# A change to a kernel

A Trainium2 kernel in raw Bass. Each change is traced through the code before it is run; then its result is given, and at the end why.

## The inputs

From the reference program:

~~~python
D_MODEL = 1024
BATCH = 1
SEQ = 1024
DEPTH = 1
DEC_BATCH = 1
DEC_SEQ = 64
PAST_LEN = 256
CHUNK = 64
Q_BLOCK = 128
RET_HEADS = 4
RET_DK = 128
RET_DV = 256
MLA_HEADS = 8
Q_LORA = 512
KV_LORA = 256
NOPE_DIM = 128
ROPE_DIM = 64
V_DIM = 128
D_FF = ((8 * D_MODEL // 3 + 255) // 256) * 256
ROPE_BASE = 10000.0
EPS = 1e-6
RET_QK_W = RET_HEADS * RET_DK
RET_V_W = RET_HEADS * RET_DV
MLA_Q_W = MLA_HEADS * (NOPE_DIM + ROPE_DIM)
MLA_KV_W = MLA_HEADS * (NOPE_DIM + V_DIM)
MLA_V_W = MLA_HEADS * V_DIM
IN_W = 2 * RET_QK_W + 2 * RET_V_W + Q_LORA + KV_LORA + ROPE_DIM + 2 * D_MODEL
kernel_name = "retnet_mla_parallel_gated_stream_step"
_drawn_inputs = setup_inputs
def setup_inputs(seed: int = 0) -> dict:
    key = jax.random.key(seed)
    ks = jax.random.split(key, 24)
    f32 = jnp.float32
    def w(k, shape, fan_in):
        return jax.random.normal(k, shape, f32) * fan_in ** -0.5
    def gain(k, shape):
        return 1.0 + 0.02 * jax.random.normal(k, shape, f32)
    return {
        "x_prompt": jax.random.normal(ks[0], (BATCH, SEQ, D_MODEL), f32),
        "x_sample": jax.random.normal(ks[1], (DEC_BATCH, DEC_SEQ, D_MODEL), f32),
        "cache_ckv": jax.random.normal(ks[2], (DEPTH, DEC_BATCH, PAST_LEN, KV_LORA), f32),
        "cache_kpe": jax.random.normal(ks[3], (DEPTH, DEC_BATCH, PAST_LEN, ROPE_DIM), f32),
        "state_ret": 0.5 * jax.random.normal(ks[4], (DEPTH, DEC_BATCH, RET_HEADS, RET_DK, RET_DV), f32),
        "norm_mix_w": gain(ks[5], (DEPTH, D_MODEL)),
        "w_in": w(ks[6], (DEPTH, D_MODEL, IN_W), D_MODEL),
        "q_norm_w": gain(ks[7], (DEPTH, Q_LORA)),
        "w_uq": w(ks[8], (DEPTH, Q_LORA, MLA_Q_W), Q_LORA),
        "kv_norm_w": gain(ks[9], (DEPTH, KV_LORA)),
        "w_ukv": w(ks[10], (DEPTH, KV_LORA, MLA_KV_W), KV_LORA),
        "ret_gn_w": gain(ks[11], (DEPTH, RET_V_W)),
        "w_ret_o": w(ks[12], (DEPTH, RET_V_W, D_MODEL), RET_V_W),
        "w_mla_o": w(ks[13], (DEPTH, MLA_V_W, D_MODEL), MLA_V_W),
        "w_out": w(ks[14], (DEPTH, D_MODEL, D_MODEL), D_MODEL),
        "norm_ffn_w": gain(ks[15], (DEPTH, D_MODEL)),
        "w_gate_up": w(ks[16], (DEPTH, D_MODEL, 2 * D_FF), D_MODEL),
        "w_down": w(ks[17], (DEPTH, D_FF, D_MODEL), D_FF),
        "norm_final_w": gain(ks[18], (D_MODEL,)),
    }
def setup_inputs(seed=0):
    import zlib
    import numpy as np
    out = dict(_drawn_inputs(seed))
    spreads = {}
    factors = {'q_norm_w': 8.0,
     'kv_norm_w': 2.734,
     'ret_gn_w': 8.0,
     'norm_ffn_w': 4.03,
     'norm_final_w': 8.358,
     'cache_ckv': 2.794,
     'cache_kpe': 3.891}
    for name, (base, spread) in spreads.items():
        noise = np.random.default_rng([zlib.crc32(name.encode()), seed]).standard_normal(out[name].shape)
        drawn = base * np.exp(spread * noise) if base else spread * noise
        out[name] = __import__('jax').numpy.asarray(drawn.astype(out[name].dtype))
    for name, factor in factors.items():
        out[name] = (out[name] * factor).astype(out[name].dtype)
    return out
~~~

## The kernel

This version passes the check below. Parts that the changes do not touch are left out, as marked.

~~~python
from contextlib import ExitStack
import concourse.bass as bass
from concourse import mybir
F32 = mybir.dt.float32
F32R = mybir.dt.float32r
ALU = mybir.AluOpType
ACT = mybir.ActivationFunctionType
AX = mybir.AxisListType
P = 128
D_MODEL = 1024
SEQ = 1024
DEC = 64
# ... lines 13 to 24 left out
WIDE = 384
FT = D_FF // P
FFN_GROUPS = ((0, 4), (4, 6), (10, 6), (16, 6))
HALF = TOK // 2
QUARTER = HALF // 2
UP_PAIRS = FT
FIN_CHUNKS = ((0, 448), (448, 832), (832, 1088))
X_OPENS, Y_OPENS, Z_OPENS = 0, 1, 3
# ... lines 33 to 42 stand in the diff
LOADED = STEPS * MIX_OUT
PIECES = 16
U = TOK * 4
A_ORDER = (0, 1, 4, 5, 6, 2, 3)
CQ_AT, CKV_AT, KPE_AT = {0: 0, 1: 1, 5: 2, 6: 3}, {2: 0, 3: 1}, 4
SQUARE_OF = {1: 0, 3: 1, 5: 1, 6: 0}
# ... lines 49 to 59 left out
OCTET_ITEMS = ((I_OCT, 1), (I_OCT + 8, 2), (I_OCT + 24, 2), (I_OCT + 9, 2), (I_OCT + 25, 2), (I_OCT + 40, 1))
I_FFN = I_OCT + 8 * OCTETS
# ... lines 62 to 71 left out
        at = divmod(i, 9)
# ... lines 73 to 142 left out
def build(nc, a, o):
    with ExitStack() as ctx:
        base = (nc.sbuf_base + 63) // 64 * 64
        def at(name, offset, shape, dt=F32):
# ... lines 147 to 153 left out
        TMP = 24576
# ... lines 155 to 186 left out
        x_inv = at("x_inv", TMP + 3 * 4 * WIDE, [TOK])
# ... lines 188 to 230 left out
        S_AT = (26, 0, 12)
        s_raw = [region(f"s_raw{i}", S_AT[i], [4, HALF]) for i in range(3)]
# ... lines 233 to 289 left out
        ps = ctx.enter_context(nc.psum_tensor("ps", [P, 8, 512], F32))
# ... lines 291 to 294 left out
        gate_spill = nc.dram_tensor("gate_spill", (2, 8, P, TOK), F32, kind="Internal").ap()
        s_x, s_ym, s_yg = [nc.dram_tensor(f"s_{name}", (STEPS, P, 4, HALF), F32, kind="Internal").ap()
                                for name in ("x", "ym", "yg")]
        yr_spill = nc.dram_tensor("yr_spill", (8, P, TOK), F32, kind="Internal").ap()
# ... lines 299 to 303 left out
        consts_in = sem("consts_in")
# ... lines 305 to 368 left out
        s_in = [sem(f"s_in{i}") for i in range(3)]
# ... lines 370 to 375 left out
        oct_done = sem("oct_done")
        o_copy = sem("o_copy")
        o_read = sem("o_read")
# ... lines 379 to 382 left out
        c_scaled = sem("c_scaled")
        c_act = sem("c_act")
        c_out = [sem(f"c_out{q}") for q in range(4)]
        m_gated = sem("m_gated")
# ... lines 387 to 389 left out
        sm_out, SY_OUT = x_in[0:STEPS], 48 + 32
        h_out, H_OUT = c_out, 64
# ... lines 392 to 413 left out
        s_high = sem("s_high")
# ... lines 415 to 500 left out
        def tail_of(c):
            return (0, HALF) if c in (C11, C12) else (HALF, TOK)
        def tile_of(c, p):
            return p if c in (C21, C11) else p + 4
        def acc(c, p):
            c0, c1 = tail_of(c)
# ... lines 507 to 514 stand in the diff
            return 8 * turn_of(o) + (4 if c in (C12, C21) else 0) + p + 1
        def wait_final(engine, o, c, p):
            engine.wait_ge(final_p if c in (C11, C12) else final_v, final_at(o, c, p))
        def m_sum_at(o, name, p):
            if o == GATE_RET:
                return 4 * p + ("S1", "S2", "S3", "S4").index(name) + 1
# ... lines 521 to 527 stand in the diff
            i = 2 * piece_group(o, c) + p // 2
            engine.wait_ge(piece_in[i], PIECE_BASE[i] + 16 * (PIECE_OCTETS.index(o) + 1))
        def operand_turn(o, n):
            s, p = divmod(n, 4)
            if p not in (1, 2) or (o, s) == (MIX_OUT, STEPS - 1):
                return None
            return STEPS * o + s + 1, p - 1
        def operand_raw(j, part_of):
            tiles = slice(2 * part_of, 2 * part_of + 2)
            if j < LOADED:
# ... lines 538 to 544 stand in the diff
                return raw0[:, first:last, :, :]
            return hg[:, first:last, 0:4 * P].rearrange("p i (k c) -> p i k c", c=P)
        def raw_row(pair, i):
            return raw0[:, i, :, :] if pair % 2 == 0 else hg[:, i, 0:4 * P].rearrange("p (k c) -> p k c", c=P)
        def quarters(ap):
            return ap.rearrange("p (h c) -> p h c", h=2)
        def bank_pair(name, pair):
            b = {"X": 6 * (pair % 2), "Y": 2, "Z": 4}[name]
            return ps[:, b:b + 2, 0:QUARTER]
        def acc_tiles(c, tiles):
            c0, c1 = tail_of(c)
            first = tile_of(c, 0)
            return hg[:, first + tiles.start:first + tiles.stop, c0:c1]
# ... lines 558 to 590 left out
        def _(sp):
# ... lines 592 to 643 left out
            def job_load(job):
# ... lines 645 to 652 left out
                first, step = OCTET_ITEMS[o]
# ... lines 654 to 698 left out
            def row_load(j, half):
                o, s = divmod(j, STEPS)
                if j >= ROWS:
                    sp.wait_ge(ot_low, 4 * (j - ROWS) + 2 * half + 2)
                first, step = OCTET_ITEMS[o]
                dst = t_rows[j % ROWS][:, 2 * half:2 * half + 2, :]
                if s in SUM_PLACE:
# ... lines 706 to 712 stand in the diff
            def operand_load(j):
# ... lines 714 to 739 stand in the diff
                    src = a["x"][:, tile:tile + 2, c0:c1]
                else:
                    source = {GATE_RET: yr_spill, BRANCH_RET: gate_spill[0], BRANCH_MLA: gate_spill[1]}[o]
                    src = source[tile:tile + 2, :, c0:c1].rearrange("n p c -> p n c")
                sp.dma_start(dst, src).then_inc(piece_in[2 * piece_group(o, c) + half], 16)
            def first_loads(c):
# ... lines 746 to 749 left out
                elif c == 6:
                    sp.wait_ge(prep_out, 16 * STEPS * 8)
# ... lines 752 to 760 left out
            def octet_transfers(o, n):
                s, p = divmod(n, 4)
                j = STEPS * o + s
                if o == GATE_RET and n == 0:
                    sp.wait_ge(z_done, 9 * RH)
                    sp.wait_ge(u_done, 9 * RH)
                if o < OCTETS:
                    if p == 0 and j + 2 < LOADED:
                        operand_load(j + 2)
                    if p in (0, 2) and j + ROWS < STEPS * OCTETS:
                        row_load(j + ROWS, p // 2)
                    if o == GATE_RET and n == 1:
                        for b in range(2):
                            sp.wait_ge(zt_out[b], 32 * 18)
                    for octet, c, at in ((GATE_RET, C11, 1), (GATE_RET, C12, 9), (GATE_RET, C22, 13), (GATE_RET, C21, 17),
                                         (BRANCH_RET, C12, 1), (BRANCH_RET, C22, 5), (BRANCH_RET, C21, 9),
# ... lines 777 to 789 stand in the diff
                g = UNITS * o + n
                late, m = divmod(g - 3, UNITS)
                if late in (GATE_A, GATE_B) and m // 4 in RESULT_OF and m % 2:
                    result_store(late, RESULT_OF[m // 4], m % 4 // 2)
                late, m = divmod(g - 1, UNITS)
                if late == MIX_OUT and m // 4 in RESULT_OF and m % 2:
                    residual_store(RESULT_OF[m // 4], m % 4 // 2)
                late, m = divmod(g - 5, UNITS)
                if late == GATE_RET and m // 4 in (1, 4, 5) and m % 2:
                    operand_store({1: 0, 4: 1, 5: 6}[m // 4], m % 4 // 2)
                if o == GATE_A and n in (14, 22):
                    for s in (2, 3, 4, 5):
                        operand_store(s, n // 16)
            def result_store(o, c, half):
                tile, (c0, c1) = tile_of(c, 2 * half), tail_of(c)
                sp.wait_ge(c_act, 16 * o + 4 * c + 2 * half + 2)
                sp.dma_start(gate_spill[o - GATE_A, tile:tile + 2, :, c0:c1].rearrange("n p c -> p n c"),
                             acc_tiles(c, slice(2 * half, 2 * half + 2))).then_inc(c_out[c], 16)
            def residual_store(c, half):
                tile, (c0, c1) = tile_of(c, 2 * half), tail_of(c)
                sp.wait_ge(o_read, read_at(MIX_OUT, RESULT_STEP[c], 2 * half + 1))
                sp.dma_start(h_spill[tile:tile + 2, :, c0:c1].rearrange("n p c -> p n c"),
                             piece_tiles[piece_group(MIX_OUT, c)][:, 2 * half:2 * half + 2, :]).then_inc(h_out[c], 16)
            def operand_store(s, half):
                c = {0: C11, 1: C12, 6: C22, 2: C11, 3: C21, 4: C12, 5: C22}[s]
                if s in (0, 1, 6):
                    wait_final(sp, GATE_RET, c, 2 * half + 1)
                else:
                    sp.wait_ge(m_sum, m_sum_at(GATE_RET, {2: "S2", 3: "S1", 4: "S4", 5: "S3"}[s], 2 * half + 1))
                tiles = slice(2 * half, 2 * half + 2)
# ... lines 820 to 963 left out
        def _(pe):
# ... lines 965 to 993 left out
            def token_sums(bank, src):
                for a in range(TILES):
                    L = P if a < TILES - 1 else DEC
# ... lines 997 to 1156 left out
            for h in range(RH):
                b = h % 2
                for s in retention_steps(h):
# ... lines 1160 to 1165 left out
                    L = c1 - c0
# ... lines 1167 to 1202 left out
            def octet_unit(o, s, p):
                n, j = UNITS * o + 4 * s + p, STEPS * o + s
                opens = s in OPENING_STEPS
                pe.wait_ge(ot_low, n + 1)
                if s == 0 and o:
                    pe.wait_ge(o_read, read_at(o - 1, STEPS - 1, p))
                elif s == 0:
# ... lines 1210 to 1212 left out
                    elif p == 1:
                        pe.wait_ge(zt_copy, 9 * RH)
                        pe.wait_ge(kd_copy, 9 * RH)
                    elif p == 2:
# ... lines 1217 to 1226 stand in the diff
                    for k in range(4):
                        if p == 0 and half == 0 and k % 2 == 0:
                            pe.wait_ge(so_low, 2 * j + k // 2 + 1)
                        last = product(ps[:, 2 * p + half, 0:QUARTER], th[:, k, :], tl[:, k, :],
                                       s_hi[j % 3][:, k, cols], s_lo[j % 3][:, k, cols], k == 0 and opens, k == 3, not opens)
                last.then_inc(oct_done, 1)
            def square_sums(i):
                first = NORM_COLUMN + 10 * (i >= 8) + (5 if i // 4 in (C21, C22) else 0)
                pe.wait_ge(sq_done, i + 1)
                for a in range(5):
                    L = P if a < 4 else HALF - 4 * P
# ... lines 1238 to 1240 left out
            def norm_rows(upper):
# ... lines 1242 to 1244 left out
                for bank, c0, c1 in ((6, 0, 2 * P), (7, 2 * P, 4 * P), (7, 4 * P, HALF)):
                    L = min(P, c1 - c0)
# ... lines 1247 to 1252 left out
            for o in range(OCTETS):
                for s in range(STEPS):
# ... lines 1255 to 1264 left out
            def seven_products(pair):
                for j in FIRST_ORDER if pair == 0 else range(7):
# ... lines 1267 to 1270 left out
                    if pair == 0 and j in (X_OPENS, Y_OPENS, Z_OPENS):
                        pe.wait_ge(o_read, read_at(MIX_OUT, STEPS - 1, {X_OPENS: 0, Y_OPENS: 1, Z_OPENS: 2}[j]))
# ... lines 1273 to 1284 left out
                    for half in range(2):
                        cols = slice(QUARTER * half, QUARTER * (half + 1))
                        for k in range(4):
                            wh, wl = (th[:, k, :], tl[:, k, :]) if i is None else (th[:, i, k, :], tl[:, i, k, :])
                            last = product(out[:, half, :], wh, wl, sx_hi[j][:, k, cols], sx_lo[j][:, k, cols],
                                           k == 0 and j in (X_OPENS, Y_OPENS, Z_OPENS), k == 3,
                                           j not in (X_OPENS, Y_OPENS, Z_OPENS))
# ... lines 1292 to 1298 stand in the diff
                        norm_rows(5 - j)
            for pair in range(UP_PAIRS):
                seven_products(pair)
# ... lines 1302 to 1339 left out
        def _(act):
# ... lines 1341 to 1352 left out
            def x_squares(tiles):
                for t in tiles:
                    if t > 2:
                        act.wait_ge(summed, t - 2)
                    dst = square[t % 2] if t else x_sum
                    nc.scalar.activation(dst[:, :], xt[:, t, :], ACT.Square).then_inc(squared, 1)
            def latent(j, groups=range(NG)):
                for g in groups:
# ... lines 1361 to 1367 left out
                    dst = {0: q_sum, 2: kv_sum}[j] if j in (0, 2) else square[SQUARE_OF[j]]
# ... lines 1369 to 1417 left out
            def projection(h, kind, g):
# ... lines 1419 to 1426 left out
                elif kind == "V":
                    full = 4 if g < 2 else 2
                    dst = v_hi[b][:, 4 * g:4 * g + full, :]
                    src = ps[:, bank, 0:full * P].rearrange("p (t e) -> p t e", t=full)
                    ins = nc.scalar.activation(dst, src, ACT.Copy)
                    if g == 2:
                        ins = nc.scalar.activation(v_hi[b][0:DEC, 10, :], ps[0:DEC, bank, 256:384], ACT.Copy)
# ... lines 1434 to 1468 left out
            def prep_gains(q):
                act.wait_ge(prep_in, 32 * q + 32)
                for i in range(2):
                    t = q + 4 * i
                    nc.scalar.activation(prep_tile[i][:, :], prep_tile[i][:, :], ACT.Copy,
                                         scale=gains[:, G_MIX + t:G_MIX + t + 1]).then_inc(prep_gain, 1)
            def weights_octet(u):
                o, m = divmod(u, UNITS)
# ... lines 1477 to 1479 left out
                else:
                    act.wait_ge(oct_done, u - 3)
                j = STEPS * o + s
                act.wait_ge(row_in[j % ROWS][p // 2], 16 * (j // ROWS + 1))
                nc.scalar.activation(t_hi[u % 4][:, :, :].rearrange("p k c -> p (k c)"), t_rows[j % ROWS][:, p, :],
                                     ACT.Copy).then_inc(ot_high, 1)
            def operand_octet(j, part_of):
                if j < LOADED:
                    act.wait_ge(s_in[j % 3], 16 * (j // 3 + 1))
                else:
# ... lines 1490 to 1496 stand in the diff
                  .then_inc(so_high, 1)
            shared_key()
            latent(6)
# ... lines 1500 to 1508 left out
            for head in range(MH):
                for s in attention_steps(head):
# ... lines 1511 to 1527 left out
                    elif s[0] == "T":
                        _, nk, nq = keys_of(tile)
                        q0 = P * (tile % 2) if tile < 8 else P
                        for i, (k0, nb) in enumerate(t_blocks(tile)):
# ... lines 1532 to 1538 left out
                            ins = nc.scalar.activation(pt_hi[:, k0:k0 + full, q0:q0 + nq], src, ACT.Copy)
                            if tile == 8:
                                ins = nc.scalar.activation(pt_hi[0:DEC, 2, q0:q0 + nq],
# ... lines 1542 to 1552 left out
            for h in range(RH):
                for s in retention_steps(h):
# ... lines 1555 to 1559 left out
                    L = P if c < 8 else DEC
# ... lines 1561 to 1578 left out
                    elif s[0] == "Z":
# ... lines 1580 to 1582 left out
                        for j in range(2):
                            ins = nc.scalar.activation(zt[n % 2][:, j, 0:L], ps[:, 2, j * P:j * P + L], ACT.Copy,
                                                       scale=gains[:, G_GN + 2 * h + j:G_GN + 2 * h + j + 1])
                        ins.then_inc(zt_copy, 1)
            def weights_high(pair, step):
                before = 7 * (pair - 1)
                if step == "A":
                    act.wait_ge(pair_in[pair % 2], 32 * (pair // 2 + 1))
                    if pair:
                        act.wait_ge(q_done, before + 2)
                    else:
                        act.wait_ge(oct_done, UNITS * MIX_OUT + 20)
                    dst, src = t01_hi[:, :, :, :], raw_rows(pair, 0, 2)
                elif step == "B":
                    act.wait_ge(tw_sum, 4 * pair + 3)
                    if pair:
                        act.wait_ge(q_done, before + (3 if pair > 1 else 4))
                    dst, src = t2_hi[:, :, :], raw_row(pair, 0)
                elif step == "C":
                    act.wait_ge(tw_sum, 4 * pair + 2)
                    if pair:
                        act.wait_ge(q_done, before + 6)
                    else:
                        act.wait_ge(oct_done, UNITS * OCTETS - 2)
                    dst, src = t35_hi[:, :, :, :], raw_rows(pair, 2, 4)
                elif step == "D3":
                    if pair:
                        act.wait_ge(q_done, before + (5 if pair > 1 else 6))
                    else:
                        act.wait_ge(oct_done, UNITS * OCTETS - 3)
                    dst, src = t64_hi[:, 1, :, :], t3_row[:, :, :]
                else:
                    act.wait_ge(tw_sum, 4 * pair + 4)
                    if pair:
# ... lines 1617 to 1642 stand in the diff
                act.wait_ge(o_read, read_at(MIX_OUT, RESULT_STEP[c], p))
                if i >= 4:
                    act.wait_ge(sq_read, i - 3)
                nc.scalar.activation(sq[i % 4][:, :], piece(MIX_OUT, c, p), ACT.Square).then_inc(sq_done, 1)
            def norm_row_copy(upper):
                act.wait_ge(stat_done, STAT_FFN + 1 + upper)
                first = HALF * upper
                for bank, c0, c1 in ((6, 0, 2 * P), (7, 2 * P, HALF)):
                    ins = nc.scalar.activation(res_inv[:, first + c0:first + c1], ps[:, bank, 0:c1 - c0], ACT.Copy)
                ins.then_inc(root_done, 1)
            def residual_gain(c, p):
                t = tile_of(c, p)
                act.wait_ge(o_read, read_at(MIX_OUT, RESULT_STEP[c], p))
                if c == C22:
                    act.wait_ge(so_low, 2 * (STEPS * OCTETS - 1) + p // 2 + 1)
                else:
                    act.wait_ge(m_sum, m_sum_at(BRANCH_MLA, "S4" if c == C12 else "S3", p))
                nc.scalar.activation(acc(c, p), piece(MIX_OUT, c, p), ACT.Copy, scale=gains[:, G_F + t:G_F + t + 1])\
                  .then_inc(h_gain, 1)
            def operand_high(j, src, blocks=slice(0, 4)):
                nc.scalar.activation(sx_hi[j][:, blocks, :], src, ACT.Copy).then_inc(s_high, 1)
            for o in range(OCTETS):
                for n in range(UNITS):
                    g = UNITS * o + n
                    s, p = divmod(n, 4)
                    if g + 3 < UNITS * OCTETS:
# ... lines 1669 to 1672 left out
                    late, m = divmod(g - 2, UNITS)
                    if late in (GATE_RET, GATE_A, GATE_B) and m // 4 in RESULT_OF:
                        gate_function(late, RESULT_OF[m // 4], m % 4)
                    if late == MIX_OUT and m // 4 in RESULT_OF:
# ... lines 1677 to 1679 left out
                    if o == MIX_OUT and 14 <= n < 18:
                        residual_gain(C11, n - 14)
                    if o == MIX_OUT and 15 <= n < 19:
                        act.wait_ge(h_gain, n - 14)
                        operand_high(0, acc(C11, n - 15), n - 15)
                    if o == MIX_OUT and n == 21:
                        weights_high(0, "A")
                    if o == MIX_OUT and n in (23, 24):
                        tiles = slice(2 * (n - 23), 2 * (n - 22))
# ... lines 1689 to 1696 stand in the diff
            residual_gain(C21, 3)
            act.wait_ge(s_sum_p, 3)
            act.wait_ge(ot_low, UNITS * OCTETS)
            operand_high(3, acc_tiles(C21, slice(0, 2)), slice(0, 2))
            for p in (2, 3):
                act.wait_ge(s_sum_p, 2 * p + 1)
                operand_high(3, acc(C21, p), p)
            def part(dst, pair, name):
                nc.scalar.activation(quarters(dst[:, :]), bank_pair(name, pair), ACT.Copy).then_inc(x_part, 1)
            def gated_high(pair, half):
# ... lines 1707 to 1711 left out
                nc.scalar.activation(y_ring[half][:, 0, :], y_full32[half][:, :], ACT.Copy).then_inc(y_high, 1)
            def down_high(d):
                m = FFN_GROUPS[d // 8][1]
                act.wait_ge(d_stage_in[d % 2], 16 * (d // 2 + 1))
                nc.scalar.activation(down_weights(d)[0], d_stage[d % 2][:, 0:m, :], ACT.Copy).then_inc(dw_high, 1)
# ... lines 1717 to 1811 left out
        def _(dve):
# ... lines 1813 to 1879 left out
            def rows(first, col):
                for g in range(NG):
                    for a in range(3 * g, 3 * g + 3):
                        ins = nc.vector.tensor_scalar(diag[:, a * P:(a + 1) * P], eye[:, :], col[:, a:a + 1], None, ALU.mult)
# ... lines 1884 to 1936 left out
            def projection(h, kind, g):
# ... lines 1938 to 1958 left out
                elif kind == "V":
                    full = 4 if g < 2 else 2
                    ins = low(v_lo[b][:, 4 * g:4 * g + full, :],
                              ps[:, bank, 0:full * P].rearrange("p (t e) -> p t e", t=full),
                              v_hi[b][:, 4 * g:4 * g + full, :])
                    if g == 2:
                        ins = low(v_lo[b][0:DEC, 10, :], ps[0:DEC, bank, 256:384], v_hi[b][0:DEC, 10, :])
# ... lines 1966 to 1979 left out
            def ret_projection(h, kind, g):
# ... lines 1981 to 1990 left out
                else:
                    L = P if g < 8 else DEC
# ... lines 1993 to 2020 left out
            for head in range(MH):
                for s in attention_steps(head):
# ... lines 2023 to 2046 left out
                    elif s[0] == "T":
# ... lines 2048 to 2050 left out
                        for i, (k0, nb) in enumerate(t_blocks(tile)):
# ... lines 2052 to 2055 left out
                            ins = low(pt_lo[:, k0:k0 + full, q0:q0 + nq], src, pt_hi[:, k0:k0 + full, q0:q0 + nq])
                            if tile == 8:
                                ins = low(pt_lo[0:DEC, 2, q0:q0 + nq], ps[0:DEC, 4 + t % 2, 2 * P:2 * P + nq],
# ... lines 2059 to 2070 left out
            for h in range(RH):
                nc.vector.tensor_scalar(z_col[:, h, :], x_col[:, :], dcol[:, h, 0:1], None, ALU.mult)
                nc.vector.tensor_scalar(kd_col[:, h, 0:8], x_col[:, 0:8], dcol[:, h, 1:2], None, ALU.mult)
                ins = nc.vector.tensor_scalar(kd_col[:, h, 8:9], x_col[:, 8:9], dcol[:, h, 2:3], None, ALU.mult)
            ins.then_inc(set_up, 1)
            for h in range(RH):
                gamma = 1.0 - 2.0 ** (-5.0 - h)
                for s in retention_steps(h):
# ... lines 2079 to 2083 left out
                    L = P if c < 8 else DEC
# ... lines 2085 to 2090 left out
                    elif s[0] == "B":
                        state = s_prompt[h % 2] if c < 8 else s_sample[h % 2]
                        dve.wait_ge(u_done, n + 1)
                        nc.vector.scalar_tensor_tensor(state[:, :], state[:, :], gamma ** L, ps[:, 4, 0:DV],
                                                       ALU.mult, ALU.add).then_inc(state_f, 1)
# ... lines 2096 to 2101 left out
                    elif s[0] == "N":
# ... lines 2103 to 2105 left out
                        nc.vector.tensor_scalar(zn[n % 2][0:L, :], zs[n % 2][0:L, :], mv[0:L, n % 2, 0:1],
                                                rstd[0:L, n % 2, :], ALU.subtract, ALU.mult).then_inc(z_norm, 1)
            for part_of in range(2):
                operand_octet_low(0, part_of)
            def weights_low(pair, step):
                dve.wait_ge(tw_high, 5 * pair + 1 + ("A", "B", "C", "D3", "D4").index(step))
                if step == "A":
                    ins = low(t01_lo[:, :, :, :], raw_rows(pair, 0, 2), t01_hi[:, :, :, :])
                elif step == "B":
                    ins = low(t2_lo[:, :, :], raw_row(pair, 0), t2_hi[:, :, :])
                elif step == "C":
                    if pair == 0:
                        dve.wait_ge(oct_done, UNITS * OCTETS - 1)
                    ins = low(t35_lo[:, :, :, :], raw_rows(pair, 2, 4), t35_hi[:, :, :, :])
                elif step == "D3":
                    if pair == 0:
                        dve.wait_ge(oct_done, UNITS * OCTETS)
                    ins = low(t64_lo[:, 1, :, :], t3_row[:, :, :], t64_hi[:, 1, :, :])
# ... lines 2124 to 2176 stand in the diff
                if o == GATE_RET:
                    dve.wait_ge(c_act, 4 * c + p + 1)
# ... lines 2179 to 2185 stand in the diff
                low(sx_lo[j][:, blocks, :], src, sx_hi[j][:, blocks, :]).then_inc(s_low, 1)
            def fourth_sum(p):
                dve.wait_ge(s_sum_p, 2 * p + 2)
                dve.wait_ge(s_low, A12_AT)
                nc.vector.tensor_tensor(acc(C12, p), acc(C12, p), acc(C11, p), ALU.subtract).then_inc(s_sum_v, 1)
            for o in range(OCTETS):
                for n in range(UNITS):
                    g = UNITS * o + n
                    s, p = divmod(n, 4)
# ... lines 2195 to 2201 stand in the diff
                    ahead = operand_turn(o, n)
                    if ahead:
                        operand_octet_low(*ahead)
                    late, m = divmod(g - 3, UNITS)
                    if late == GATE_RET and m >= 20:
                        features_final(late, RESULT_OF[m // 4], m % 4)
                    if o == MIX_OUT and n == 7:
                        dve.wait_ge(oct_done, UNITS * o + 8)
                        nc.vector.memset(ps[:, 7, NORM_COLUMN:NORM_COLUMN + 20], 0.0).then_inc(set_up, 1)
                    if o == MIX_OUT and 16 <= n < 20:
                        operand_low(0, n - 15, acc(C11, n - 16), n - 16)
                    if o == MIX_OUT and n == 22:
                        weights_low(0, "A")
                    if o == MIX_OUT and n in (24, 25):
                        tiles = slice(2 * (n - 24), 2 * (n - 23))
                        dve.wait_ge(h_out[C12], H_OUT + 32)
# ... lines 2218 to 2227 stand in the diff
            operand_low(3, S1_AT - 2, acc_tiles(C21, slice(0, 2)), slice(0, 2))
            for p in (2, 3):
                dve.wait_ge(s_sum_p, 2 * p + 2)
                operand_low(3, S1_AT - 3 + p, acc(C21, p), p)
            for tiles in (slice(0, 2), slice(2, 4)):
                operand_low(2, S2_AT - 2 + tiles.stop // 2, acc_tiles(C11, tiles), tiles)
# ... lines 2234 to 2243 left out
            def gate_scaled(pair):
                dve.wait_ge(y_full, pair + 1)
                nc.vector.tensor_tensor(c11[:, :], c11[:, :], res_inv[:, 0:HALF], ALU.mult).then_inc(c11_scaled, 1)
            for pair in range(UP_PAIRS):
                n = pair + 1
                more = n < UP_PAIRS
                if pair == 0:
                    dve.wait_ge(oct_done, UNITS * OCTETS)
                    dve.wait_ge(sq_read, 16)
                    nc.vector.tensor_scalar(norm_var, ps[:, 7, NORM_COLUMN:NORM_COLUMN + 10], 1.0 / D_MODEL, EPS,
                                            ALU.mult, ALU.add).then_inc(var_done, 1)
                    dve.wait_ge(var_done, 4)
                    nc.vector.scalar_tensor_tensor(norm_var, ps[:, 7, NORM_COLUMN + 10:NORM_COLUMN + 20], 1.0 / D_MODEL, norm_var,
                                                   ALU.mult, ALU.add).then_inc(var_done, 1)
# ... lines 2258 to 2370 left out
        def _(pool):
# ... lines 2372 to 2396 left out
            def fill(what, h, kind, g):
                key = (what, h, kind, g)
                if key in rot_index and (what == "R" or h == 0):
                    c0, c1 = GROUPS[g]
                    total = {"R": rot_total, "Q": rq[h % 2], "K": rk[h % 2]}[kind]
                    dst = total[:, 0:c1 - c0] if kind == "R" else total[:, c0:c1]
# ... lines 2403 to 2456 left out
            for h in range(RH):
# ... lines 2458 to 2460 left out
                for s in retention_steps(h):
                    if s[0] == "F":
                        fill(*s[1:])
                    elif s[0] == "B":
                        n = 9 * h + s[1]
                        L = P if s[1] < 8 else DEC
                        pool.wait_ge(z_stat, n + 1)
                        nc.gpsimd.tensor_scalar(veps[0:L, n % 2, :], mv[0:L, n % 2, 1:2], EPS, None, ALU.add)\
# ... lines 2469 to 2476 left out
            def weight_sums(pair, step):
                b11, b21, b12, b22 = (raw_row(pair, i) for i in range(4))
                if step == 0:
# ... lines 2480 to 2491 left out
            def features_final(o, c, p):
                if o == GATE_RET:
                    pool.wait_ge(c_act, 4 * c + p + 1)
# ... lines 2495 to 2504 stand in the diff
                    wait_final(pool, GATE_RET, C21, p)
                    nc.gpsimd.tensor_tensor(bm(C21, p), bm(C21, p), bm(C22, p), ALU.add).then_inc(m_sum, 1)
                elif name == "S2":
                    pool.wait_ge(sm_out[0], SY_OUT)
                    pool.wait_ge(m_sum, m_sum_at(GATE_RET, "S1", p))
                    nc.gpsimd.tensor_tensor(bm(C11, p), bm(C21, p), bm(C11, p), ALU.subtract).then_inc(m_sum, 1)
                elif name == "S3":
                    pool.wait_ge(sm_out[6], SY_OUT)
                    pool.wait_ge(m_sum, m_sum_at(GATE_RET, "S2", p))
                    nc.gpsimd.tensor_tensor(bm(C22, p), bm(C22, p), bm(C11, p), ALU.subtract).then_inc(m_sum, 1)
                else:
                    pool.wait_ge(sm_out[1], SY_OUT)
                    nc.gpsimd.tensor_tensor(bm(C12, p), bm(C12, p), bm(C11, p), ALU.subtract).then_inc(m_sum, 1)
            def merged_sums(name, p):
                if name == "S1":
                    wait_final(pool, BRANCH_MLA, C21, p)
                    nc.gpsimd.tensor_tensor(bm(C21, p), acc(C21, p), acc(C22, p), ALU.add).then_inc(m_sum, 1)
                elif name == "S2":
                    pool.wait_ge(m_sum, m_sum_at(BRANCH_MLA, "S1", p))
                    nc.gpsimd.tensor_tensor(bm(C22, p), bm(C21, p), acc(C11, p), ALU.subtract).then_inc(m_sum, 1)
                elif name == "S4":
                    pool.wait_ge(m_sum, m_sum_at(BRANCH_MLA, "S2", p))
                    nc.gpsimd.tensor_tensor(bm(C12, p), acc(C12, p), bm(C22, p), ALU.subtract).then_inc(m_sum, 1)
                else:
                    nc.gpsimd.tensor_tensor(bm(C11, p), acc(C11, p), acc(C21, p), ALU.subtract).then_inc(m_sum, 1)
            def up_sums(name, p):
                if name == "S1":
                    pool.wait_ge(h_gain, 4 * C21 + p + 1)
                    nc.gpsimd.tensor_tensor(acc(C21, p), acc(C21, p), acc(C22, p), ALU.add).then_inc(s_sum_p, 1)
# ... lines 2534 to 2542 left out
            for o in range(OCTETS):
                for n in range(UNITS):
                    g = UNITS * o + n
                    late, m = divmod(g - 3, UNITS)
# ... lines 2547 to 2550 left out
                    late, m = divmod(g - 2, UNITS)
# ... lines 2552 to 2571 left out
            for upper in range(2):
                for piece_of in range(5):
                    L = P if piece_of < 4 else HALF - 4 * P
                    c0 = HALF * upper + P * piece_of
                    k = 5 * upper + piece_of
                    ins = nc.gpsimd.tensor_scalar(diag_f[0:L, c0:c0 + L], eye[0:L, 0:L], norm_inv[0:L, k:k + 1],
# ... lines 2578 to 2591 left out
def kernel(**inputs):
# ... lines 2593 to 2639 left out
    for first, tiles in FFN_GROUPS:
# ... lines 2641 to 2680 left out
    ins = {k: nc.dram_tensor(f"in_{k}", v.shape, F32, kind="ExternalInput").ap() for k, v in arrays.items()}
# ... lines 2682 to 2694 left out
~~~

## The check

Each version is built for the chip and then run in the instruction-level simulator with its race detector on. The run must end, and the outputs must be finite and agree with the reference within bounds. A version can fail by a data race, a semaphore race, a deadlock, NaN or inf, wrong values, a read of memory that it has not written, or a refusal by the build. The simulator fills memory that was never written with NaN and refuses most reads of bytes that still belong to an earlier tile. The race detector takes semaphore waits and drains, with what follows from them, as order. Queue order serves between TensorE's matmuls and transposes, except in the row-tile case below; on another engine it does not order a compute instruction's write after an earlier compute instruction's read, whatever the distance. It also counts as data races, when nothing orders them, two engines on one PSUM bank and 32-partition quadrant, reads included; two matmuls from different row tiles of one tiling mode into one bank and quadrant; and two Pool instructions in which different Q7 cores both read or both write the same 16 partitions, the cores being counted from each operand's start partition. A wait on an engine's compute instruction covers its earlier compute instructions. Most reads of SBUF or PSUM bytes last written under another tensor's name are refused, padding included.

## Change 1, to the kernel above

~~~diff
--- before.py
+++ after.py
@@ -33,10 +33,11 @@
 FIRST_ORDER = (0, 1, 3, 2, 5, 4, 6)
 OCTETS, STEPS, UNITS = 6, 7, 28
 GATE_RET, GATE_A, GATE_B, BRANCH_RET, BRANCH_MLA, MIX_OUT = range(OCTETS)
-OPENING_STEPS = (0, 2, 5)
+OPENING_STEPS = (0, 1, 5)
 ROWS = 3
 SUM_PLACE = {2: 0, 6: 1, 3: 2, 5: 3}
 JOBS = OCTETS * 4 * 2
+QUADRANT_OPERAND = {0: 1, 1: 0, 6: 6}
 C11, C12, C22, C21 = range(4)
 RESULT_STEP = (1, 4, 5, 6)
 RESULT_OF = {1: C11, 4: C12, 5: C22, 6: C21}
@@ -507,8 +508,22 @@
             return hg[:, tile_of(c, p), c0:c1]
         def bm(c, p):
             return bm_tiles[c][:, p, :]
+        def copy_at(o, s, p):
+            return 12 * o + 4 * (0, None, 1, 2)[s] + p + 1
         def read_at(o, s, p):
-            return 24 * o + 4 * (s - 1) + p + 1
+            return 16 * o + 4 * (s - 1 if o == MIX_OUT else (1, 4, 5, 6).index(s)) + p + 1
+        def wait_read(engine, o, s, p):
+            if s == 0 or s in (2, 3) and o < MIX_OUT:
+                engine.wait_ge(o_copy, copy_at(o, s, p))
+            else:
+                engine.wait_ge(o_read, read_at(o, s, p))
+        def wait_scaled(engine, o, c, p):
+            if c == C12:
+                engine.wait_ge(o_read, read_at(o, RESULT_STEP[c], p))
+            elif o in (GATE_RET, GATE_A, GATE_B):
+                engine.wait_ge(c_scaled, 12 * o + 4 * (C11, C22, C21).index(c) + p + 1)
+            else:
+                engine.wait_ge(m_gated, 12 * (o - BRANCH_RET) + 4 * (C11, C22, C21).index(c) + p + 1)
         def turn_of(o):
             return 0 if o == GATE_RET else 1
         def final_at(o, c, p):
@@ -521,7 +536,7 @@
             return 16 + {"S1": 2 * p, "S2": 2 * p + 1, "S4": 8 + p, "S3": 12 + p}[name] + 1
         PIECE_OCTETS = (GATE_RET, BRANCH_RET, BRANCH_MLA, MIX_OUT)
         def piece_group(o, c):
-            return {C12: 0, C22: 1, C21: 2, C11: 3}[c] if o == MIX_OUT else c
+            return {C11: 0, C21: 1, C22: 2, C12: 3}[c] if o == MIX_OUT else c
         def piece(o, c, p):
             return piece_tiles[piece_group(o, c)][:, p, :]
         def wait_piece(engine, o, c, p):
@@ -538,7 +553,7 @@
                 return s_raw[j % 3][:, tiles, :]
             s = j % STEPS
             if s in (0, 1, 6):
-                return acc_tiles({0: C11, 1: C12, 6: C22}[s], tiles)
+                return acc_tiles({0: C12, 1: C11, 6: C22}[s], tiles)
             return bm_tiles[{2: C22, 3: C21, 4: C12, 5: C11}[s]][:, tiles, :]
         def raw_rows(pair, first, last):
             if pair % 2 == 0:
@@ -706,7 +721,7 @@
                     src = t_sums[o, 2 * half:2 * half + 2, :, SUM_PLACE[s], :].rearrange("n p c -> p n c")
                 else:
                     first += step * ((4 if s == 4 else 0) + 2 * half)
-                    k = 0 if s == 0 else 4
+                    k = 0 if s == 1 else 4
                     src = W[first:first + 2 * step:step].rearrange("n p k c -> p n k c")[:, :, k:k + 4, :]
                     dst = dst.rearrange("p n (k c) -> p n k c", c=P)
                 sp.dma_start(dst, src).then_inc(row_in[j % ROWS][half], 16)
@@ -714,26 +729,21 @@
                 o, s = divmod(j, STEPS)
                 if j > 2:
                     sp.wait_ge(oct_done, 4 * (j - 2))
+                place = QUADRANT_OPERAND.get(s, s)
                 if o == BRANCH_RET:
-                    sp.wait_ge(sm_out[s], SY_OUT)
+                    sp.wait_ge(sm_out[place], SY_OUT)
                 source = (s_x, s_x, s_x, s_yg, s_ym)[o]
-                sp.dma_start(s_raw[j % 3][:, :, :], source[s]).then_inc(s_in[j % 3], 16)
+                sp.dma_start(s_raw[j % 3][:, :, :], source[place]).then_inc(s_in[j % 3], 16)
             def piece_load(o, c, half):
                 before, p = piece_group(o, c), 2 * half + 1
                 if o == BRANCH_RET:
                     wait_final(sp, GATE_RET, before, p)
                     sp.wait_ge(c_out[c], 32)
                 elif o == BRANCH_MLA:
-                    if c == C11:
-                        sp.wait_ge(o_read, read_at(BRANCH_RET, 1, p))
-                    else:
-                        sp.wait_ge(m_gated, 4 * (c - 1) + p + 1)
+                    wait_scaled(sp, BRANCH_RET, c, p)
                     sp.wait_ge(c_out[c], 64)
                 elif o == MIX_OUT:
-                    if before == C11:
-                        sp.wait_ge(o_read, read_at(BRANCH_MLA, 1, p))
-                    else:
-                        sp.wait_ge(m_gated, 12 + 4 * (before - 1) + p + 1)
+                    wait_scaled(sp, BRANCH_MLA, before, p)
                 tile, (c0, c1) = tile_of(c, 2 * half), tail_of(c)
                 dst = piece_tiles[piece_group(o, c)][:, 2 * half:2 * half + 2, :]
                 if o == MIX_OUT:
@@ -777,13 +787,13 @@
                                          (BRANCH_MLA, C12, 1), (BRANCH_MLA, C22, 5), (BRANCH_MLA, C21, 9)):
                         if octet == o and n in (at, at + 2):
                             piece_load(o, c, (n - at) // 2)
-                    for octet, c, at in ((BRANCH_RET, C11, 21), (BRANCH_MLA, C11, 21), (MIX_OUT, C12, 17), (MIX_OUT, C22, 21)):
+                    for octet, c, at in ((BRANCH_RET, C11, 21), (BRANCH_MLA, C11, 21), (MIX_OUT, C11, 17), (MIX_OUT, C21, 21)):
                         if octet == o + 1 and n in (at, at + 2):
                             piece_load(octet, c, (n - at) // 2)
                     if o == BRANCH_MLA and n in (25, 27):
-                        piece_load(MIX_OUT, C21, (n - 25) // 2)
+                        piece_load(MIX_OUT, C22, (n - 25) // 2)
                     if o == MIX_OUT and n in (1, 3):
-                        piece_load(MIX_OUT, C11, (n - 1) // 2)
+                        piece_load(MIX_OUT, C12, (n - 1) // 2)
                     if o == MIX_OUT and n == 17:
                         sp.wait_ge(ot_low, UNITS * MIX_OUT + 20)
                         pair_load(0)
@@ -1217,10 +1227,8 @@
                         pe.wait_ge(state_f, 9 * RH)
                     else:
                         pe.wait_ge(p_free, own[-1])
-                elif s == 1:
-                    pe.wait_ge(o_copy, 4 * o + p + 1)
-                else:
-                    pe.wait_ge(o_read, read_at(o, s - 1, p))
+                else:
+                    wait_read(pe, o, s - 1, p)
                 th, tl = t_hi[n % 4], t_lo[n % 4]
                 for half in range(2):
                     cols = slice(QUARTER * half, QUARTER * (half + 1))
@@ -1292,7 +1300,7 @@
                     last.then_inc(q_done, 1)
                     if pair == 0 and j in (0, 3):
                         if j == 0:
-                            pe.wait_ge(o_read, 24 * OCTETS)
+                            pe.wait_ge(o_read, read_at(MIX_OUT, STEPS - 1, 3))
                         for i in (12, 13) if j == 0 else (14, 15):
                             square_sums(i)
                     if pair == 0 and j in (5, 4):
@@ -1490,7 +1498,7 @@
                     act.wait_ge(oct_done, 4 * (j - 2))
                     s, p = j % STEPS, 2 * part_of + 1
                     if s in (0, 1, 6):
-                        wait_final(act, BRANCH_MLA, {0: C11, 1: C12, 6: C22}[s], p)
+                        wait_final(act, BRANCH_MLA, {0: C12, 1: C11, 6: C22}[s], p)
                     else:
                         act.wait_ge(m_sum, m_sum_at(BRANCH_MLA, {2: "S2", 3: "S1", 4: "S4", 5: "S3"}[s], p))
                 nc.scalar.activation(s_hi[j % 3][:, 2 * part_of:2 * part_of + 2, :], operand_raw(j, part_of), ACT.Copy)\
@@ -1617,26 +1625,23 @@
                         act.wait_ge(q_done, before + 7)
                     dst, src = t64_hi[:, 0, :, :], raw_row(pair, 1)
                 nc.scalar.activation(dst, src, ACT.Copy).then_inc(tw_high, 1)
-            def first_product_copy(o, p):
-                u = UNITS * o + p
-                act.wait_ge(oct_done, u + 1)
-                if u == 0:
+            def bank_copy(o, s, p):
+                c = {0: C11, 2: C21, 3: C22}[s]
+                act.wait_ge(oct_done, UNITS * o + 4 * s + p + 1)
+                if (o, s, p) == (GATE_RET, 0, 0):
                     act.wait_ge(prep_out, 16 * STEPS * 8)
                     for b in range(2):
                         act.wait_ge(zt_out[b], 32 * 18)
                         act.wait_ge(state_out[b], 16 * RH)
                 if o == GATE_A:
-                    wait_final(act, GATE_RET, C12, p)
+                    wait_final(act, GATE_RET, c, p)
                 elif o in (GATE_B, BRANCH_RET):
-                    act.wait_ge(c_out[C12], 32 * (o - 1))
+                    act.wait_ge(c_out[c], 32 * (o - 1))
                 elif o == BRANCH_MLA:
-                    act.wait_ge(m_gated, 4 * (C12 - 1) + p + 1)
-                nc.scalar.activation(quarters(acc(C12, p)), ps[:, 2 * p:2 * p + 2, 0:QUARTER], ACT.Copy).then_inc(o_copy, 1)
+                    wait_scaled(act, BRANCH_RET, c, p)
+                nc.scalar.activation(quarters(acc(c, p)), ps[:, 2 * p:2 * p + 2, 0:QUARTER], ACT.Copy).then_inc(o_copy, 1)
             def gate_function(o, c, p):
-                if c == C11:
-                    act.wait_ge(o_read, read_at(o, 1, p))
-                else:
-                    act.wait_ge(c_scaled, 12 * o + 4 * (c - 1) + p + 1)
+                wait_scaled(act, o, c, p)
                 nc.scalar.activation(acc(c, p), acc(c, p), ACT.Silu if o == GATE_RET else ACT.Sigmoid).then_inc(c_act, 1)
             def residual_square(i):
                 c, p = divmod(i, 4)
@@ -1689,8 +1694,8 @@
                         act.wait_ge(h_gain, 4 * C12 + tiles.stop)
                         act.wait_ge(h_out[C11], H_OUT + 32)
                         operand_high(1, acc_tiles(C12, tiles), tiles)
-                    if s == 0 and o < MIX_OUT:
-                        first_product_copy(o, p)
+                    if s in (0, 2, 3) and o < MIX_OUT:
+                        bank_copy(o, s, p)
             weights_high(0, "B")
             weights_high(0, "C")
             residual_gain(C21, 2)
@@ -2124,53 +2129,45 @@
                 else:
                     ins = low(t64_lo[:, 0, :, :], raw_row(pair, 1), t64_hi[:, 0, :, :])
                 ins.then_inc(tw_low, 1)
+            def residual_added(s, p):
+                c = (C11, C11, C21, C22, C12, C22, C21)[s]
+                dve.wait_ge(oct_done, UNITS * MIX_OUT + 4 * s + p + 1)
+                if s in (0, 2, 3, 4):
+                    wait_piece(dve, MIX_OUT, c, p)
+                at = quarters(piece(MIX_OUT, c, p)[:, :])
+                nc.vector.tensor_tensor(at, ps[:, 2 * p:2 * p + 2, 0:QUARTER], at, ALU.add).then_inc(o_read if s else o_copy, 1)
             def bank_read(o, s, p):
                 dve.wait_ge(oct_done, UNITS * o + 4 * s + p + 1)
                 bank = ps[:, 2 * p:2 * p + 2, 0:QUARTER]
-                c = {1: C11, 2: C21, 3: C22, 4: C12, 5: C22, 6: C21}[s]
-                if o == MIX_OUT:
-                    at = quarters(piece(o, c, p)[:, :])
-                    if s == 1:
-                        wait_piece(dve, o, c, p)
-                    nc.vector.tensor_tensor(at, bank, at, ALU.add).then_inc(o_read, 1)
-                    return
-                if s < 4 and o == GATE_A:
-                    wait_final(dve, GATE_RET, c, p)
-                elif s < 4 and o == GATE_B or (o, s) == (BRANCH_MLA, 1):
-                    dve.wait_ge(c_out[c], 32 if o == GATE_B else 64)
-                elif s in (2, 3) and o == BRANCH_RET:
-                    dve.wait_ge(c_out[c], 64)
-                elif s in (2, 3) and o == BRANCH_MLA:
-                    dve.wait_ge(m_gated, 4 * (c - 1) + p + 1)
-                if s > 1:
-                    kept = acc(C12, p) if s < 5 else acc(c, p)
-                    nc.vector.tensor_tensor(quarters(acc(c, p)), bank, quarters(kept), ALU.add).then_inc(o_read, 1)
+                if s != 4:
+                    c = {1: C11, 5: C22, 6: C21}[s]
+                    dve.wait_ge(o_copy, copy_at(o, {1: 0, 5: 3, 6: 2}[s], p))
+                    nc.vector.tensor_tensor(quarters(acc(c, p)), bank, quarters(acc(c, p)), ALU.add).then_inc(o_read, 1)
                 elif o in (GATE_RET, GATE_A, GATE_B):
-                    if o == GATE_RET and p == 0:
-                        dve.wait_ge(consts_in, 64)
-                    nc.vector.tensor_tensor(quarters(acc(c, p)), bank, quarters(x_inv[:, 0:HALF]), ALU.mult)\
+                    if o == GATE_A:
+                        wait_final(dve, GATE_RET, C12, p)
+                    elif o == GATE_B:
+                        dve.wait_ge(c_out[C12], 32)
+                    nc.vector.tensor_tensor(quarters(acc(C12, p)), bank, quarters(x_inv[:, 0:HALF]), ALU.mult)\
                       .then_inc(o_read, 1)
                 else:
-                    wait_piece(dve, o, c, p)
-                    if o == BRANCH_RET and p == 0:
-                        for step in range(STEPS):
-                            dve.wait_ge(sm_out[step], SY_OUT)
-                    dst = bm(c, p) if o == BRANCH_RET else acc(c, p)
-                    nc.vector.tensor_tensor(quarters(dst), bank, quarters(piece(o, c, p)[:, :]), ALU.mult).then_inc(o_read, 1)
-            def first_product_added(p):
-                dve.wait_ge(oct_done, UNITS * MIX_OUT + p + 1)
-                for c in (C12, C22, C21):
-                    wait_piece(dve, MIX_OUT, c, p)
-                    at = quarters(piece(MIX_OUT, c, p)[:, :])
-                    ins = nc.vector.tensor_tensor(at, ps[:, 2 * p:2 * p + 2, 0:QUARTER], at, ALU.add)
-                ins.then_inc(o_copy, 1)
+                    if o == BRANCH_MLA:
+                        dve.wait_ge(c_out[C12], 64)
+                    wait_piece(dve, o, C12, p)
+                    dst = bm(C12, p) if o == BRANCH_RET else acc(C12, p)
+                    nc.vector.tensor_tensor(quarters(dst), bank, quarters(piece(o, C12, p)[:, :]), ALU.mult).then_inc(o_read, 1)
             def result_scaled(o, c, p):
                 c0, c1 = tail_of(c)
                 dve.wait_ge(o_read, read_at(o, RESULT_STEP[c], p))
                 if o in (GATE_RET, GATE_A, GATE_B):
+                    if (o, c, p) == (GATE_RET, C11, 0):
+                        dve.wait_ge(consts_in, 64)
                     nc.vector.tensor_tensor(acc(c, p), acc(c, p), x_inv[:, c0:c1], ALU.mult).then_inc(c_scaled, 1)
                 else:
                     wait_piece(dve, o, c, p)
+                    if (o, c, p) == (BRANCH_RET, C11, 0):
+                        for step in range(STEPS):
+                            dve.wait_ge(sm_out[step], SY_OUT)
                     dst = bm(c, p) if o == BRANCH_RET else acc(c, p)
                     nc.vector.tensor_tensor(dst, acc(c, p), piece(o, c, p)[:, :], ALU.mult).then_inc(m_gated, 1)
             def features_final(o, c, p):
@@ -2179,7 +2176,7 @@
                     wait_piece(dve, o, c, p)
                     nc.vector.tensor_tensor(bm(c, p), acc(c, p), piece(o, c, p)[:, :], ALU.mult).then_inc(final_v, 1)
                 else:
-                    dve.wait_ge(m_gated, 12 + 4 * (c - 1) + p + 1)
+                    wait_scaled(dve, o, c, p)
                     nc.vector.tensor_tensor(acc(c, p), acc(c, p), bm(c, p), ALU.add).then_inc(final_v, 1)
             def operand_low(j, count, src, blocks=slice(0, 4)):
                 dve.wait_ge(s_high, count)
@@ -2195,7 +2192,7 @@
                     if g + 3 < UNITS * OCTETS:
                         weights_octet_low(g + 3)
                     late, m = divmod(g - 1, UNITS)
-                    if late in range(MIX_OUT) and m >= 16:
+                    if late in range(MIX_OUT) and m // 4 in (1, 5, 6):
                         result_scaled(late, RESULT_OF[m // 4], m % 4)
                         if late == BRANCH_MLA and m >= 20:
                             features_final(late, RESULT_OF[m // 4], m % 4)
@@ -2218,10 +2215,10 @@
                         operand_low(1, A12_AT - 25 + n, acc_tiles(C12, tiles), tiles)
                     if o == MIX_OUT and n == 27:
                         weights_low(0, "B")
-                    if s:
+                    if o == MIX_OUT:
+                        residual_added(s, p)
+                    elif s not in (0, 2, 3):
                         bank_read(o, s, p)
-                    elif o == MIX_OUT:
-                        first_product_added(p)
             nc.vector.memset(norm_half, -0.5).then_inc(set_up, 1)
             weights_low(0, "C")
             dve.wait_ge(s_sum_p, 4)
@@ -2495,10 +2492,7 @@
                     wait_piece(pool, o, c, p)
                     nc.gpsimd.tensor_tensor(bm(c, p), acc(c, p), piece(o, c, p)[:, :], ALU.mult).then_inc(final_p, 1)
                 else:
-                    if c == C11:
-                        pool.wait_ge(o_read, read_at(o, 1, p))
-                    else:
-                        pool.wait_ge(m_gated, 12 + 4 * (c - 1) + p + 1)
+                    wait_scaled(pool, o, c, p)
                     nc.gpsimd.tensor_tensor(acc(c, p), acc(c, p), bm(c, p), ALU.add).then_inc(final_p, 1)
             def gated_sums(name, p):
                 if name == "S1":
~~~

### Trace

1. Hunks, in order.
 - OPENING_STEPS becomes (0, 1, 5), and QUADRANT_OPERAND is new.
 - `copy_at`, `read_at`, `wait_read`, `wait_scaled`: new counts for o_copy, o_read, c_scaled, m_gated.
 - `piece_group` for MIX_OUT is reordered; `operand_raw` swaps C11 and C12 for s 0 and 1; `row_load` moves k = 0 to s == 1; `operand_load` goes through `place`.
 - `piece_load` waits and the MIX_OUT load schedule are renamed by group.
 - PE waits go through `wait_read`; `seven_products` uses read_at.
 - ACT: `operand_octet` finals swapped; `bank_copy` on s 0, 2, 3 replaces `first_product_copy`; `gate_function` waits change.
 - DVE: `residual_added`, `bank_read`, `result_scaled`, `features_final` and the loop conditions. Pool: the `features_final` wait.

2. Algebra. Call the products Q0..Q6 by step. The banks hold Q0 at s=0; s=1 opens again, so s=1..4 hold Q1, Q1+Q2, Q1+Q2+Q3, Q1+..+Q4; s=5 opens, giving Q5, then Q5+Q6. C11 = Q0 copied, then Q1 added. C21 = s=2 bank plus s=6 bank; C22 = s=3 plus s=5; C12 = s=4 bank alone. The old code had Q0 as the shared product, added to every result. Sharing the s=1 product now requires the two products swapped. Weights: `k = 0 if s == 1 else 4` gives s=0 the former s=1 weights. Operands: place 1 for s=0, and C12 in `operand_raw`. Both sides swap, so the results agree.

3. o_read count. Octets 0 to 4 increment at s 1, 4, 5, 6: 16 each, 80 in all. MIX_OUT increments at s 1..6: 24, total 104. `read_at(5, 6, 3)` = 80 + 20 + 4 = 104. A middle value, read_at(2, 4, 1) = 32 + 4 + 2 = 38, is the 38th DVE increment. Correct.

4. o_copy count. Twelve per octet from ACT, 60 in all, then 4 from DVE at MIX_OUT s=0 (61..64). copy_at(5, 0, 0) = 61. Could ACT and DVE increments swap? DVE passes `bank_read(4, 5, 3)`, which waits copy_at(4, 3, 3) = 60, before it reaches MIX_OUT. So all ACT increments precede.

5. c_scaled and m_gated. DVE calls `result_scaled` for m // 4 in (1, 5, 6), so C11, C22, C21 in that order, 12 per octet. The index (C11, C22, C21) matches; C21 p=3 comes at n=0 of the next octet, before its C11. C12 goes to o_read at step 4, where the product is already scaled. Both counts hold.

6. PSUM order for one p. PE s=1 waits o_copy s=0; s=2 waits o_read s=1; s=3 and s=4 wait o_copy s=2 and s=3; s=5 waits o_read s=4. Each reader waits its own oct_done, so ACT and DVE never read one bank together. In MIX_OUT s=2, 3 go to o_read, which `residual_added` increments. The accumulation restarts only after the copy, so no bank conflict appears.

7. Norm columns in bank 7. The memset at MIX_OUT n=7 waits oct_done +8, so the s=1 opening unit for bank 7 is finished. PE next writes the bank at n=11, after o_read(5, 1, 3), which DVE increments after the memset. The Trainium skill's PSUM page says an opening matmul clears bits over the whole bank. The s=1 opening precedes the memset, s=2 no longer clears, and s=5 clears as before, with i >= 8 in other columns. Clear bits plus zero data leave the sums sound.

8. ACT writes to acc(C11), acc(C21), acc(C22). GATE_A: `wait_final(act, GATE_RET, c, p)`. GATE_B and BRANCH_RET: c_out[c] at 32 and 64, which the stores of GATE_A and GATE_B reach. BRANCH_MLA: m_gated of BRANCH_RET, the last reader. In GATE_RET the first copy waits prep_out, zt_out and state_out, and PE's so_low puts the DVE retention work before it. Tile 0 rather than tile 4 goes first; the region layout is left out, but those waits stand ahead of every copy.

9. DVE writes to C12 at s=4. GATE_A waits C12's final; GATE_B waits c_out[C12] >= 32; BRANCH_RET writes bm(C12), after `result_scaled(BRANCH_RET, C11, 0)` at n=5 waited every sm_out; BRANCH_MLA waits c_out 64, and BRANCH_RET leaves acc(C12) untouched. The consts_in wait moved to `result_scaled(GATE_RET, C11, 0)`, n=5, ahead of the s=4 use of x_inv at n=16.

10. Read after write on DVE. The skill's VectorE page warns that the engine's drain does not make it safe. bank_read s=1 → result_scaled waits o_read. MIX_OUT C11 s=0 → s=1: oct_done of s=1 follows PE's wait on o_copy s=0. C22 s=3 → s=5 and C21 s=2 → s=6 likewise pass through PE. ACT copies are met by `dve.wait_ge(o_copy, ...)`.

11. Pieces. Groups 0..3 in MIX_OUT are now C11, C21, C22, C12, loaded at BRANCH_MLA 17/19, 21/23, 25/27 and MIX_OUT 1/3. `before` is the group number: 0 and 2, 3 wait m_gated, 1 waits o_read step 4. Group 3, p=3 needs `result_scaled` at MIX_OUT n=0, which DVE issues before `residual_added`. First use s = 0, 2, 3, 4 has `wait_piece`; no cycle arises.

12. MIX_OUT operands. j=35 is prepared at BRANCH_MLA n=25, 26 and waits C12's final; its inputs are ready from n=16..19. j=36 reads acc(C11) at MIX_OUT n=1, 2. Can `residual_gain(C11)` overwrite it early? It waits o_read(5, 1, p), which follows PE step 1 and its so_low for j=36; closed.

13. Queue progress. ACT at n=6 waits c_scaled, issued by DVE at n=5; DVE's weights for n+3 need ACT's earlier turn. ACT at n=12 waits oct_done 13, which needs its own n=8 copy. No wait points forward.

14. `operand_load(0)` now reads s_x[1]. The waits guarding the first s_x loads, lines 746 to 760, are partly left out; the printed prep_out wait says nothing of s_x itself. For BRANCH_RET the wait follows place.

15. Weighing. No fault follows from the printed lines. The riskiest new access is ACT's copy into acc(C11), closed by the final, c_out and m_gated waits in `bank_copy`; the unseen guard on s_x is the residual doubt. The forecast is a pass.

Verdict before the run: it passes the check (chance of passing: 82 in 100).

### Result

The version failed with a data race.

~~~text
RaceCondition: Single-core race (core 0)
WRITE(sx_hi1_190) without proper synchronization with prior op READ(pieces3_174) that updates c_out1 to 80, but this WRITE only waited on c_out1 >= 64. The prior op is SDMA packets on HWDGE queue of SP (qSPDynamicHW) engines 0,1,2,3,4,5,6,7,8,9,10,11,12,13,14,15 (#614 on engine 0).
Prior Instruction I-1366 :  SP DMACopy wait:S[o_read]>=94 out=[dt.float32@h_spill_set+557056:[[1088, 128], [139264, 2], [1, 544]]] in=[dt.float32@pieces3_174_set:[[2176, 128], [544, 2], [1, 544]]] queue=qSPDynamicHW mode=Copy oob_is_err=True cce_op=AluOpType.bypass single_packet=False ant_dge_precooked=True  update:S[c_out1]+=16
Current Instruction I-19958 : ACT Activation wait:S[c_out0]>=96 out=[dt.float32r@sx_hi1_190_set:[[2176, 128], [1, 1088]]] in=[dt.float32@hg_187_set+4352:[[8704, 128], [1088, 2], [1, 544]], 0, 1, 0] func=ActivationFunctionType.Copy  update:S[s_high]++1
~~~

## Trying a fix

The prior op is `residual_store(C12, 0)`: `read_at(MIX_OUT, 4, 1)` = 80 + 12 + 2 = 94, its o_read wait. It reads pieces3 and brings c_out1 to 80. The writer is `operand_high(1, ...)`, whose sx_hi1 lies over pieces3; its own wait is c_out0 >= 96. The c_out1 >= 64 is only what it knew from earlier waits. The new `piece_group` line set this off: group 3 held C11 and now holds C12, while the wait still names `h_out[C11]`. Both C12 stores must be awaited, c_out1 >= 96. The twin wait, before `operand_low(1, ...)`, named C12 for group 0, which now holds C11; sx_lo1 likely lies over pieces0. It has so far been covered by ACT's C11 wait through s_high, so both names must be exchanged together.

~~~diff
--- before.py
+++ after.py
@@ -1693,5 +1693,5 @@
                         tiles = slice(2 * (n - 23), 2 * (n - 22))
                         act.wait_ge(h_gain, 4 * C12 + tiles.stop)
-                        act.wait_ge(h_out[C11], H_OUT + 32)
+                        act.wait_ge(h_out[C12], H_OUT + 32)
                         operand_high(1, acc_tiles(C12, tiles), tiles)
                     if s in (0, 2, 3) and o < MIX_OUT:
@@ -2212,5 +2212,5 @@
                     if o == MIX_OUT and n in (24, 25):
                         tiles = slice(2 * (n - 24), 2 * (n - 23))
-                        dve.wait_ge(h_out[C12], H_OUT + 32)
+                        dve.wait_ge(h_out[C11], H_OUT + 32)
                         operand_low(1, A12_AT - 25 + n, acc_tiles(C12, tiles), tiles)
                     if o == MIX_OUT and n == 27:
~~~

Each engine again waits for both stores out of the group it waited for before the change. C12 is stored at MIX_OUT n=18 and 20, on o_read 94 and 96, ahead of ACT's wait at n=23; C11 is stored at n=6 and 8. No cycle shows. The risk is a wait in the left-out lines that still names the old result of group 1 or 2, where C22 and C21 changed places. That keeps the chance below certainty. Chance of passing: 80 in 100.

The patched version failed with a data race.

~~~text
RaceCondition: Single-core race (core 0)
WRITE(s3_raw_201) without proper synchronization with prior op READ(pieces1_172) that updates c_out3 to 80, but this WRITE only waited on c_out3 >= 64. The prior op is SDMA packets on HWDGE queue of SP (qSPDynamicHW) engines 0,1,2,3,4,5,6,7,8,9,10,11,12,13,14,15 (#618 on engine 0).
Prior Instruction I-1374 :  SP DMACopy wait:S[o_read]>=102 out=[dt.float32@h_spill_set+544:[[1088, 128], [139264, 2], [1, 544]]] in=[dt.float32@pieces1_172_set:[[2176, 128], [544, 2], [1, 544]]] queue=qSPDynamicHW mode=Copy oob_is_err=True cce_op=AluOpType.bypass single_packet=False ant_dge_precooked=True  update:S[c_out3]+=16
[cut]
~~~

### A second try, on top of the first

The run shows that the race on pieces3 is gone and that another one it hid now shows: the risk named in the forecast. The message is cut before the writing instruction. `residual_store(C21, 0)` waits for `read_at(MIX_OUT, 6, 1)` = 80 + 20 + 2 = 102, reads pieces1 and brings c_out3 to 80; the writer of s3_raw knew only c_out3 >= 64. The new `piece_group` exchanged C22 and C21 in groups 1 and 2, while the writer, in left-out lines, likely still waits for the C22 stores. The new order needs only C11 early, in group 0. A repair can let groups 1 and 2 hold C22 and C21 again, so that the waits match their stores, and exchange the two loads, since group 1 is free at n=21 and group 2 only later.

~~~diff
--- before.py
+++ after.py
@@ -537,5 +537,5 @@
         PIECE_OCTETS = (GATE_RET, BRANCH_RET, BRANCH_MLA, MIX_OUT)
         def piece_group(o, c):
-            return {C11: 0, C21: 1, C22: 2, C12: 3}[c] if o == MIX_OUT else c
+            return {C11: 0, C22: 1, C21: 2, C12: 3}[c] if o == MIX_OUT else c
         def piece(o, c, p):
             return piece_tiles[piece_group(o, c)][:, p, :]
@@ -788,9 +788,9 @@
                         if octet == o and n in (at, at + 2):
                             piece_load(o, c, (n - at) // 2)
-                    for octet, c, at in ((BRANCH_RET, C11, 21), (BRANCH_MLA, C11, 21), (MIX_OUT, C11, 17), (MIX_OUT, C21, 21)):
+                    for octet, c, at in ((BRANCH_RET, C11, 21), (BRANCH_MLA, C11, 21), (MIX_OUT, C11, 17), (MIX_OUT, C22, 21)):
                         if octet == o + 1 and n in (at, at + 2):
                             piece_load(octet, c, (n - at) // 2)
                     if o == BRANCH_MLA and n in (25, 27):
-                        piece_load(MIX_OUT, C22, (n - 25) // 2)
+                        piece_load(MIX_OUT, C21, (n - 25) // 2)
                     if o == MIX_OUT and n in (1, 3):
                         piece_load(MIX_OUT, C12, (n - 1) // 2)
~~~

Groups 1 and 2 regain the results they held before the change, stored after the same steps 5 and 6, so left-out waits on them match again. The loads still follow the last readers: o_read for group 1, m_gated for group 2. C21 is loaded at BRANCH_MLA n=25 and 27 and first used at MIX_OUT n=8, behind `wait_piece`. The remaining risk is a left-out wait naming the old result of group 0 or 3. Chance of passing: 83 in 100.

The patched version passed the check.

The last run bears out the restored groups 1 and 2, and shows no fault for groups 0 and 3; the patched version was not run on a chip. It is a cure: change 1's step order stays, and only its exchange of C22 and C21 is taken back. That the left-out writer waits for C22's stores is a guess. Renaming that wait would be another place. The DVE hunk, resting on likely placement, was not tested alone, so its "must be exchanged together" is unproven.

## Why change 1 failed

The rule comes from the messages and from the Trainium skill's DMA page: a DMA's own full completion count shows that it has finished. C11's count says nothing of C12's. Before the change group 3 held C11, so ACT's wait named the right reader, and groups 1 and 2 held C22 and C21.

The second race follows the same rule at another group: when a buffer is given to another result, every later write over it must be ordered after the new occupant's reads. Giving groups 1 and 2 their old occupants back was enough for the check to pass, which fits a left-out wait that still names C22. A chip could store overwritten residuals; not run.

The trace in hindsight. The forecast of a pass was wrong. Step 11 stopped short. Its sentence "Groups 0..3 in MIX_OUT are now C11, C21, C22, C12" is true, but no step asked which later wait releases each group. Step 11 followed the loads into the pieces, the `before` waits and the first uses, and left out what is written over those bytes after the residual stores.

The context of change 1's own diff prints `act.wait_ge(h_out[C11], H_OUT + 32)` directly before `operand_high(1, acc_tiles(C12, tiles), tiles)`. Placing that beside the old `C11: 3`, the new `C12: 3` and the `piece_group` call in `residual_store` would have raised the question of a stale name. DVE's `h_out[C12]` wait was the matching clue for the old group 0. For groups 1 and 2 no such wait is printed, so their exchange deserved a doubt of its own.

Step 15 consequently named another access, the copy into acc(C11), as the riskiest. The semaphore counts in steps 3, 4 and 5 recount correctly.

To carry over. When a change reassigns which result lives in which buffer, follow each buffer to its last readers, DMA stores included, and check that every later write over its bytes is ordered after the new occupant's reads.
